# Transformer layer: retention and stick-breaking attention, then PEER product-key expert feed-forward

A Trainium2 kernel in Tile, and a series of changes to it. Each change is traced through the code, then its result is given.

The kernel runs the attention part in three groups of row blocks. In each group, `group` normalizes, projects with split high and low matmuls, interleaves `stick` with `other`, and merges the branches; `tail` then picks the experts while the next group, if there is one, is emitted. The first three blocks fetch expert rows by indirect DMA in `gather`, and the other blocks use a dense matrix that `hot` writes to `d_G`. All these streams are Python generators, and `mixed` fixes the code order of the streams given to it by always advancing the live one with the smallest share of its weight; the loop over `main()` advances `gather`. Tiles come from tags with few slots (`b12`, `t4`, PSUM `b` and others), the scheduler derives the semaphores from tile accesses, and a slot returns when the last access to its tile is done.

## The inputs

The reference program's inputs, by name, type and shape:

~~~text
x: float32 [1, 1024, 1024]
norm_attn: float32 [1, 1024]
w_in: float32 [1, 1024, 6656]
ret_q_norm: float32 [1, 64]
ret_k_norm: float32 [1, 64]
ret_group_norm: float32 [1, 1024]
sb_q_norm: float32 [1, 64]
sb_k_norm: float32 [1, 64]
w_branch_ret: float32 [1, 1024, 1024]
w_branch_sb: float32 [1, 512, 1024]
w_out: float32 [1, 1024, 1024]
norm_ffn: float32 [1, 1024]
peer_w_q: float32 [1, 1024, 2048]
peer_sub_keys_1: float32 [1, 128, 128]
peer_sub_keys_2: float32 [1, 128, 128]
peer_u: float32 [1, 16384, 1024]
peer_v: float32 [1, 16384, 1024]
~~~

## The kernel

This version passes the check below.

~~~python
import math
from contextlib import ExitStack
import concourse.bass as bass
import concourse.tile as tile
from concourse import mybir
from concourse._compat import with_exitstack
F32 = mybir.dt.float32
F32R = mybir.dt.float32r
BF16 = mybir.dt.bfloat16
I32 = mybir.dt.int32
U32 = mybir.dt.uint32
AF = mybir.ActivationFunctionType
OP = mybir.AluOpType
AX = mybir.AxisListType
PSUM = bass.MemoryType.PSUM
DRAM = bass.MemoryType.DRAM
D = 1024
S = 1024
P = 128
KT = D // P
NB = S // P
H = 8
NKEY = 128
TOPK = 16
EPS = 1e-6
NCAND = [TOPK // (a + 1) for a in range(TOPK)]
OFFC = [sum(NCAND[:a]) for a in range(TOPK)]
NC_ALL = sum(NCAND)
PAIRS = [(a, a + 1, NCAND[a]) for a in range(8)] + [(8, 16, 1)]
C_RQ, C_RK, C_RV, C_RG, C_SQ, C_SK, C_SV, C_GA, C_GB = 0, 512, 1024, 2048, 3072, 3584, 4096, 4608, 5632
GROUPS = [(0, 3), (3, 6), (6, 8)]
N_GATHER = 3
def hpos(h):
    u = (h % 2) * 4 + h // 2
    return slice(u * P, (u + 1) * P)
TAIL = 28.0
PACE = [5.5, 3.3]
@with_exitstack
def layer(ctx: ExitStack, tc: tile.TileContext, a: dict, out: bass.AP, dbg=None, stop=None):
    nc = tc.nc
    V, A, G, T, DQ = nc.vector, nc.scalar, nc.gpsimd, nc.tensor, nc.sync
    dram = ctx.enter_context(tc.tile_pool(name="dram", bufs=1, space=DRAM))
    const = ctx.enter_context(tc.tile_pool(name="const", bufs=1))
    gat = ctx.enter_context(tc.tile_pool(name="gat", bufs=1))
    small = ctx.enter_context(tc.tile_pool(name="small", bufs=2))
    def load_const(pool, name, shape, dt=F32):
        t = pool.tile(shape, dt, name="c_" + name)
        DQ.dma_start(t, a[name])
        return t
    def row_bcast(pool, name, n):
        t = pool.tile([P, n], F32, name="b_" + name)
        DQ.dma_start(t, bass.AP(tensor=a[name].tensor, offset=a[name].offset, ap=[[0, P], [1, n]]))
        return t
    ident = load_const(const, "ident", [P, P])
    iota = load_const(const, "iota", [P, P])
    def per_block(name, shape):
        return [dram.tile(shape, F32, name=f"{name}{b}") for b in range(NB)]
    d_sq, d_sk, d_sv = (per_block(n, [P, 512]) for n in ("d_sq", "d_sk", "d_sv"))
    d_rq, d_rk = (per_block(n, [P, 512]) for n in ("d_rq", "d_rk"))
    d_rv, d_x1, d_hn = (per_block(n, [P, D]) for n in ("d_rv", "d_x1", "d_hn"))
    d_sel = per_block("d_sel", [P, 3, P])
    ND = (NB - N_GATHER) * P
    d_hT = [[dram.tile([P, ND], F32, name=f"d_hT{u}_{k}") for k in range(KT)] for u in range(2)]
    d_G = dram.tile([P, P, ND], F32, name="d_G")
    ready = []
    g_idx = [gat.tile([P, P], I32, name=f"g_idx{b}") for b in range(N_GATHER)]
    g_gate = [gat.tile([P, P], F32, name=f"g_gate{b}") for b in range(N_GATHER)]
    SETS = {AF.Exp: "natural_log_exp_and_others", AF.Ln: "natural_log_exp_and_others",
            AF.Silu: "silu_and_others", AF.Sigmoid: "sigmoid_and_others",
            AF.Gelu_apprx_tanh: "gelu_apprx_tanh_and_others"}
    table = {"set": None, "load": None, "since": []}
    order = mybir.DependencyInfo(mybir.DependencyClass.NoSync, mybir.DependencyReason.DATA)
    def act(out, in_, func, **kw):
        s = SETS.get(func)
        if s is not None and s != table["set"]:
            load = A.preload_act_table_set(s)
            for n in table["since"]:
                tc.add_manual_dep(load.ins, n, order, reason="table")
            table.update(set=s, load=load.ins.name, since=[])
        i = A.activation(out=out, in_=in_, func=func, **kw)
        if s is not None:
            tc.add_manual_dep(i.ins, table["load"], order, reason="table")
            table["since"].append(i.ins.name)
        return i
    def rstd_of(ss, n, inv):
        m = small.tile([P, n], F32, name="rs_m")
        y = small.tile([P, n], F32, name="rs_y")
        t = small.tile([P, n], F32, name="rs_t")
        V.tensor_scalar(m, ss, inv, EPS, op0=OP.mult, op1=OP.add)
        act(out=t, in_=m, func=AF.Ln)
        act(out=y, in_=t, func=AF.Exp, scale=-0.5)
        for _ in range(2):
            V.tensor_tensor(t, y, y, op=OP.mult)
            V.tensor_tensor(t, t, m, op=OP.mult)
            V.tensor_scalar(t, t, -0.5, 1.5, op0=OP.mult, op1=OP.add)
            V.tensor_tensor(y, y, t, op=OP.mult)
        return y
    def mm3(o, l, r, start, stop):
        T.matmul(o, l[0], r[0], start=start, stop=False)
        T.matmul(o, l[0], r[1], start=False, stop=False)
        T.matmul(o, l[1], r[0], start=False, stop=stop)
    def mixed(*streams):
        had = [0.0] * len(streams)
        live = set(range(len(streams)))
        while live:
            i = min(live, key=lambda j: (had[j] / streams[j][1], j))
            try:
                c = next(streams[i][0])
            except StopIteration:
                live.discard(i)
                continue
            had[i] += c
            yield c
    def main():
        es = ExitStack()
        cb = es.enter_context(tc.tile_pool(name="cbase", bufs=1))
        hp = es.enter_context(tc.tile_pool(name="heap", bufs=1))
        ps = es.enter_context(tc.tile_pool(name="ps", bufs=1, space=PSUM))
        NW, NB12, NT4 = 2, 6, 9
        def b12(shape, dt=F32, name="b12"):
            return hp.tile(shape, dt, name=name, tag="b12", bufs=NB12)
        def t4(shape, dt=F32, name="t4"):
            return hp.tile(shape, dt, name=name, tag="t4", bufs=NT4)
        def bank(tag="mm"):
            return ps.tile([P, 512], F32, name=tag, tag=tag, bufs={"mm": 2, "b": 3, "z": 2, "c": 1}[tag])
        s_gt = load_const(cb, "s_gt", [P, P])
        s_neg = load_const(cb, "s_neg", [P, P])
        dmask = load_const(cb, "dmask", [P, H, P])
        qdec = load_const(cb, "qdec", [P, 4, P])
        kdec = load_const(cb, "kdec", [P, H])
        cdec = load_const(cb, "cdec", [P, 4])
        g_attn = load_const(cb, "norm_attn", [P, KT])
        g_grp = load_const(cb, "ret_group_norm", [P, H])
        g_sq = load_const(cb, "sb_q_norm2", [P, 1])
        g_sk = load_const(cb, "sb_k_norm2", [P, 1])
        keys = (load_const(cb, "key1T", [P, NKEY]), load_const(cb, "key2T", [P, NKEY]))
        gq = row_bcast(cb, "ret_q_norm", 64)
        gk = row_bcast(cb, "ret_k_norm", 64)
        state = cb.tile([P, 4, P], F32, name="state")
        V.tensor_scalar(g_sq, g_sq, 0.125, None, op0=OP.mult)
        V.tensor_scalar(gk, gk, 0.125, None, op0=OP.mult)
        def split_w(src, kt):
            hi = hp.tile([P, kt, 256], F32R, name="wh", bufs=NW)
            lo = hp.tile([P, kt, 256], F32R, name="wl", bufs=NW)
            sv = src.rearrange("(k p) n -> p k n", p=P)
            for k0 in range(0, kt, 2):
                raw = hp.tile([P, 2, 256], F32, name="wraw", bufs=3)
                DQ.dma_start(raw, sv[:, k0:k0 + 2])
                A.copy(hi[:, k0:k0 + 2], raw)
                V.tensor_sub(lo[:, k0:k0 + 2], raw, hi[:, k0:k0 + 2])
            return hi, lo
        def rms(rows, gain=None):
            nb = len(rows)
            ss = small.tile([P, nb], F32, name="n_ss")
            for i, x in enumerate(rows):
                sq = hp.tile([P, D], BF16, name="n_sq", tag="k2", bufs=2)
                act(out=sq, in_=x, func=AF.Square, accum_out=ss[:, i:i + 1])
            r = rstd_of(ss, nb, 1.0 / D)
            for i, x in enumerate(rows):
                if gain is None:
                    V.tensor_scalar(x, x, r[:, i:i + 1], None, op0=OP.mult)
                else:
                    V.scalar_tensor_tensor(x, x, r[:, i:i + 1], gain, op0=OP.mult, op1=OP.mult)
        def split_T(xs, gain, dst):
            n = len(xs) * P
            for k in range(KT):
                p = bank("b")
                for i, x in enumerate(xs):
                    T.transpose(p[:, i * P:(i + 1) * P], x[:, k * P:(k + 1) * P], ident)
                if gain is None:
                    A.copy(dst[0][:, k], p[:, :n])
                    V.tensor_tensor(dst[1][:, k], p[:, :n], dst[0][:, k], op=OP.subtract)
                else:
                    act(out=dst[0][:, k], in_=p[:, :n], func=AF.Copy, scale=gain[:, k:k + 1])
                    V.scalar_tensor_tensor(dst[1][:, k], p[:, :n], gain[:, k:k + 1], dst[0][:, k],
                                           op0=OP.mult, op1=OP.subtract)
        def rows_w(src, i, w):
            p = bank()
            c = slice(i * P, (i + 1) * P)
            for u in range(2):
                for k in range(KT):
                    mm3(p[:, u * 256:(u + 1) * 256], (src[0][:, k, c], src[1][:, k, c]),
                        (w[u][0][:, k], w[u][1][:, k]), k == 0, k == KT - 1)
            return p
        def cols_w(w, u, src, kt, p, n):
            c = slice(u * P, (u + 1) * P)
            for k in range(kt):
                mm3(p[:, :n], (w[0][:, k, c], w[1][:, k, c]), (src[0][:, k], src[1][:, k]), k == 0, k == kt - 1)
            return p
        def group(b0, b1):
            nb = b1 - b0
            nt = nb * P
            hl = lambda name, kt=KT: [b12([P, kt, nt], F32R, name=f"{name}{u}") for u in range(2)]
            rows = []
            for b in range(b0, b1):
                t = t4([P, D], name="x_in")
                DQ.dma_start(t, a["x"][b * P:(b + 1) * P])
                rows.append(t)
            xnT = hl("xnT")
            rms(rows)
            split_T(rows, g_attn, xnT)
            yield 5.0 * nb
            def win2(col):
                return [split_w(a["w_in"][:, col + c:col + c + 256], KT) for c in (0, 256)]
            def qk(col, dst, gain=None):
                w = win2(col)
                buf = b12([P, 2, nb, 8, 64], name="qk_buf")
                raw, sq = buf[:, 0], buf[:, 1]
                rr = raw.rearrange("p b h d -> p b (h d)")
                for i in range(nb):
                    A.copy(rr[:, i], rows_w(xnT, i, w))
                act(out=sq, in_=raw, func=AF.Square)
                ss = small.tile([P, nb * 8], F32, name="qk_ss")
                V.tensor_reduce(ss, sq.rearrange("p b h d -> p (b h) d"), axis=AX.X, op=OP.add)
                r = rstd_of(ss, nb * 8, 1.0 / 64)
                r3 = raw.rearrange("p b h d -> p (b h) d")
                V.tensor_tensor(r3, r3, r.unsqueeze(2).to_broadcast([P, nb * 8, 64]), op=OP.mult)
                if gain is None:
                    for i in range(nb):
                        DQ.dma_start(dst[b0 + i], rr[:, i])
                    return
                tab = t4([P, 4, nb, 64], name="rope")
                for u, n in enumerate(("cos", "sin")):
                    DQ.dma_start(tab[:, u], a[n][b0 * P:b1 * P].rearrange("(b p) d -> p b d", p=P))
                gb = gain.unsqueeze(1)
                V.tensor_tensor(tab[:, 2], tab[:, 0], gb.to_broadcast([P, nb, 64]), op=OP.mult)
                for lo, hi in ((0, 32), (32, 0)):
                    V.tensor_tensor(tab[:, 3, :, lo:lo + 32], tab[:, 1, :, lo:lo + 32],
                                    gb[:, :, hi:hi + 32].to_broadcast([P, nb, 32]), op=OP.mult)
                for i in range(nb):
                    cs, sn = (tab[:, 2 + u, i].unsqueeze(1).to_broadcast([P, 8, 64]) for u in range(2))
                    G.tensor_tensor(sq[:, i, :, 0:32], raw[:, i, :, 32:64], sn[:, :, 0:32], op=OP.mult)
                    G.tensor_tensor(sq[:, i, :, 32:64], raw[:, i, :, 0:32], sn[:, :, 32:64], op=OP.mult)
                    V.tensor_tensor(raw[:, i], raw[:, i], cs, op=OP.mult)
                    V.tensor_tensor(raw[:, i], raw[:, i], sq[:, i], op=OP.add)
                    DQ.dma_start(dst[b0 + i], rr[:, i])
            def vv(col, dst, c):
                w = win2(col)
                raw = b12([P, nb, 512], name="vv")
                for i in range(nb):
                    A.copy(raw[:, i], rows_w(xnT, i, w))
                    DQ.dma_start(dst[b0 + i][:, c:c + 512], raw[:, i])
            for f in ((qk, C_SQ, d_sq), (qk, C_SK, d_sk), (vv, C_SV, d_sv, 0)):
                f[0](*f[1:])
                yield 5.2 * nb
            sbT = b12([P, 2, 4, nt], F32R, name="sbT")
            y_n = None
            def stick():
                nk = b1
                for pr in range(4):
                    pc = slice(pr * P, (pr + 1) * P)
                    vp = t4([P, nk, P], name="vp")
                    for b in range(nk):
                        DQ.dma_start(vp[:, b], d_sv[b][:, pc])
                    kq = b12([P, 2 * nk * P + 4 * nt], F32R, name="kq")
                    kS = kq[:, 0:2 * nk * P].rearrange("p (h n) -> p h n", h=2)
                    qS = kq[:, 2 * nk * P:].rearrange("p (u h n) -> p u h n", u=2, h=2)
                    for hh in range(2):
                        hc = slice(pr * P + hh * 64, pr * P + hh * 64 + 64)
                        for src, nn, f0, isk in ((d_sk, nk, 0, True), (d_sq, nb, b0, False)):
                            for i0 in range(0, nn, 4):
                                n = min(4, nn - i0)
                                dup = hp.tile([P, 4, 2, 64], F32, name="dup", tag="k2", bufs=2)
                                for i in range(n):
                                    for r in range(2):
                                        DQ.dma_start(dup[:, i, r], src[f0 + i0 + i][:, hc])
                                p = bank("b")
                                for i in range(n):
                                    T.transpose(p[:, i * P:(i + 1) * P], dup[:, i].rearrange("p r d -> p (r d)"), ident)
                                c = slice(i0 * P, (i0 + n) * P)
                                pp = p[:, :n * P]
                                if isk:
                                    act(out=kS[:, hh, c], in_=pp, func=AF.Copy, scale=g_sk[:, 0:1])
                                    V.scalar_tensor_tensor(kS[64:, hh, c], pp[64:], g_sk[64:, 0:1], kS[64:, hh, c],
                                                           op0=OP.mult, op1=OP.subtract)
                                else:
                                    act(out=qS[:, 0, hh, c], in_=pp, func=AF.Copy, scale=g_sq[:, 0:1])
                                    V.scalar_tensor_tensor(qS[:, 1, hh, c], pp, g_sq[:, 0:1], qS[:, 0, hh, c],
                                                           op0=OP.mult, op1=OP.subtract)
                    yield 1.0
                    for i in range(nb):
                        b = b0 + i
                        wd = (b + 1) * P
                        dg = slice(b * P, wd)
                        ts = slice(i * P, (i + 1) * P)
                        wT = []
                        for hh in range(2):
                            zs = t4([P, D], name="zs")
                            l = t4([P, D], name="sl")
                            for c in range(0, wd, 512):
                                e = min(wd, c + 512)
                                z = bank("z")
                                T.matmul(z[:, :e - c], qS[:, 0, hh, ts], kS[:, hh, c:e], start=True, stop=False)
                                T.matmul(z[:, :e - c], qS[:, 1, hh, ts], kS[:, hh, c:e], start=False, stop=True)
                                A.copy(zs[:, c:e], z[:, :e - c])
                            zz, ll = zs[:, :wd], l[:, :wd]
                            act(out=ll, in_=zz, func=AF.Abs)
                            act(out=ll, in_=ll, func=AF.Exp, scale=-1.0)
                            act(out=ll, in_=ll, func=AF.Ln, bias=1.0)
                            V.scalar_tensor_tensor(ll, zz, 0.0, ll, op0=OP.max, op1=OP.add)
                            V.tensor_tensor(l[:, dg], l[:, dg], s_gt, op=OP.mult)
                            V.tensor_tensor_scan(ll[:, ::-1], ll[:, ::-1], ll[:, ::-1], 0.0, op0=OP.add, op1=OP.bypass)
                            V.tensor_tensor(ll, zz, ll, op=OP.subtract)
                            V.tensor_tensor(l[:, dg], l[:, dg], s_neg, op=OP.add)
                            act(out=ll, in_=ll, func=AF.Exp)
                            w = zs.rearrange("p (j t) -> p j t", t=P)
                            for j0 in range(0, b + 1, 4):
                                n = min(4, b + 1 - j0)
                                p = bank("b")
                                for j in range(n):
                                    T.transpose(p[:, j * P:(j + 1) * P], l[:, (j0 + j) * P:(j0 + j + 1) * P], ident)
                                A.copy(w[:, j0:j0 + n], p[:, :n * P].rearrange("p (j t) -> p j t", t=P))
                            wT.append(w)
                        o = bank("c")[:, :P]
                        for j in range(b + 1):
                            for hh in range(2):
                                r = slice(hh * 64, hh * 64 + 64)
                                T.matmul(o[r], vp[:, j, r], wT[hh][:, j], start=j == 0, stop=j == b)
                        A.copy(sbT[:, 0, pr, ts], o)
                        V.tensor_tensor(sbT[:, 1, pr, ts], o, sbT[:, 0, pr, ts], op=OP.subtract)
                        yield 2.0 + 0.3 * (b + 1)
            def other():
                nonlocal y_n
                for f in ((qk, C_RQ, d_rq, gq), (qk, C_RK, d_rk, gk), (vv, C_RV, d_rv, 0),
                          (vv, C_RV + 512, d_rv, 512)):
                    f[0](*f[1:])
                    yield 5.2 * nb
                y_n = []
                for i in range(nb):
                    b = b0 + i
                    rqk = t4([P, 2, 512], name="rqk")
                    rv = t4([P, D], name="rv")
                    DQ.dma_start(rqk[:, 0], d_rq[b])
                    DQ.dma_start(rqk[:, 1], d_rk[b])
                    DQ.dma_start(rv, d_rv[b])
                    rkd = hp.tile([P, H, 64], F32, name="rkd", tag="k2", bufs=2)
                    G.tensor_tensor(rkd, rqk[:, 1].rearrange("p (h d) -> p h d", d=64),
                                    kdec.unsqueeze(2).to_broadcast([P, H, 64]), op=OP.mult)
                    tq = t4([P, 2, 4, P], name="tq")
                    rqT, rkT = tq[:, 0], tq[:, 1]
                    qdT = hp.tile([P, 4, P], F32, name="qdT", tag="k2", bufs=2)
                    for u, dst in ((0, rqT), (1, rkT)):
                        p = bank("b")
                        for r in range(4):
                            T.transpose(p[:, r * P:(r + 1) * P], rqk[:, u, r * P:(r + 1) * P], ident)
                        pv = p.rearrange("p (r t) -> p r t", t=P)
                        A.copy(dst, pv)
                        if b and not u:
                            V.tensor_tensor(qdT, pv, qdec, op=OP.mult)
                    mv = small.tile([P, H, 2], F32, name="mv")
                    sT = t4([P, H, P], name="sT")
                    for e in range(2):
                        r = slice(64 * e, 64 * e + 64)
                        sc = bank("z")
                        for u in range(4):
                            T.matmul(sc[:, u * P:(u + 1) * P], rkT[r, u], rqT[r, u], start=True, stop=True)
                        V.tensor_tensor(sT[:, 4 * e:4 * e + 4], sc.rearrange("p (u t) -> p u t", t=P),
                                        dmask[:, 4 * e:4 * e + 4], op=OP.mult)
                    ys = []
                    for e in range(2):
                        r = slice(64 * e, 64 * e + 64)
                        y = bank("b")
                        ys.append(y)
                        for u in range(4):
                            h = 2 * u + e
                            yo = y[:, u * P:(u + 1) * P]
                            T.matmul(yo, sT[:, 4 * e + u], rv[:, h * P:(h + 1) * P], start=True, stop=not b)
                            if b:
                                T.matmul(yo, qdT[r, u], state[r, u], start=False, stop=True)
                            st = small.tile([P, 6], F32, name="bst", bufs=4)
                            V.bn_stats(st, yo)
                            V.bn_aggr(mv[:, h], st)
                    y_n.append(t4([P, D], name="y_n"))
                    var = small.tile([P, H], F32, name="var")
                    V.tensor_copy(var, mv[:, :, 1])
                    rs = rstd_of(var, H, 1.0)
                    for h in range(H):
                        V.tensor_scalar(y_n[i][:, h * P:(h + 1) * P], ys[h % 2][:, (h // 2) * P:(h // 2 + 1) * P],
                                        mv[:, h, 0:1], rs[:, h:h + 1], op0=OP.subtract, op1=OP.mult)
                    if b < NB - 1:
                        kv = bank("c")
                        for h in range(H):
                            r = slice(64 * (h % 2), 64 * (h % 2) + 64)
                            T.matmul(kv[r, (h // 2) * P:(h // 2 + 1) * P], rkd[:, h], rv[:, h * P:(h + 1) * P],
                                     start=True, stop=True)
                        for r in range(4):
                            kvr = kv[:, r * P:(r + 1) * P]
                            if b == 0:
                                V.tensor_copy(state[:, r], kvr)
                            else:
                                V.scalar_tensor_tensor(state[:, r], state[:, r], cdec[:, r:r + 1], kvr,
                                                       op0=OP.mult, op1=OP.add)
                    yield 8.0
            yield from mixed((stick(), 4 * (1 + nb * (2.3 + 0.3 * b1))), (other(), nb * (4 * 5.2 + 8)))
            mixT = hl("mixT")
            def branch(wsrc, src, kt, gcol, more):
                for d in range(KT):
                    if d % 2 == 0:
                        wg = split_w(a["w_in"][:, gcol + d * P:gcol + d * P + 256], KT)
                        w = split_w(wsrc[:, d * P:d * P + 256], kt)
                    pg = cols_w(wg, d % 2, xnT, KT, bank(), nt)
                    sg = t4([P, nt], name="sig")
                    act(out=sg, in_=pg[:, :nt], func=AF.Sigmoid)
                    pb = cols_w(w, d % 2, src, kt, bank("z"), nt)
                    m0, m1 = (m[:, d] for m in mixT)
                    V.tensor_tensor(sg, sg, pb[:, :nt], op=OP.mult)
                    if more:
                        V.tensor_tensor(sg, sg, m0.bitcast(F32), op=OP.add)
                        V.tensor_tensor(sg, sg, m1.bitcast(F32), op=OP.add)
                    A.copy(m0, sg)
                    G.tensor_tensor(m1, sg, m0, op=OP.subtract)
                    yield 2.6 * nb if more else 1.95 * nb
            yield from branch(a["w_branch_sb"], (sbT[:, 0], sbT[:, 1]), 4, C_GB, False)
            retT = hl("retT")
            for h in range(H):
                if h % 2 == 0:
                    w = split_w(a["w_in"][:, C_RG + h * P:C_RG + h * P + 256], KT)
                p = cols_w(w, h % 2, xnT, KT, bank(), nt)
                sl = t4([P, nt], name="silu")
                act(out=sl, in_=p[:, :nt], func=AF.Silu)
                pt = bank("b")
                for i in range(nb):
                    T.transpose(pt[:, i * P:(i + 1) * P], y_n[i][:, h * P:(h + 1) * P], ident)
                V.scalar_tensor_tensor(sl, pt[:, :nt], g_grp[:, h:h + 1], sl, op0=OP.mult, op1=OP.mult)
                A.copy(retT[0][:, h], sl)
                G.tensor_tensor(retT[1][:, h], sl, retT[0][:, h], op=OP.subtract)
                yield 1.35 * nb
            yield from branch(a["w_branch_ret"], retT, 8, C_GA, True)
            xs = []
            for i in range(nb):
                t = t4([P, D], name="x_in2")
                DQ.dma_start(t, a["x"][(b0 + i) * P:(b0 + i + 1) * P])
                xs.append(t)
            for c in range(0, D, 512):
                w = [split_w(a["w_out"][:, c + u:c + u + 256], KT) for u in (0, 256)]
                for i in range(nb):
                    V.tensor_tensor(xs[i][:, c:c + 512], xs[i][:, c:c + 512], rows_w(mixT, i, w), op=OP.add)
                yield 5.2 * nb
            for i, t in enumerate(xs):
                DQ.dma_start(d_x1[b0 + i], t)
            gf = t4([P, D], name="gf")
            DQ.dma_start(gf, bass.AP(tensor=a["norm_ffn"].tensor, offset=a["norm_ffn"].offset, ap=[[0, P], [1, D]]))
            rms(xs, gf)
            for i, t in enumerate(xs):
                DQ.dma_start(d_hn[b0 + i], t)
            if stop == "base":
                return
            hT = hl("hT")
            split_T(xs, None, hT)
            if b1 > N_GATHER:
                s0 = max(b0, N_GATHER)
                for u in range(2):
                    for k in range(KT):
                        DQ.dma_start(d_hT[u][k][:, (s0 - N_GATHER) * P:(b1 - N_GATHER) * P],
                                     hT[u][:, k, (s0 - b0) * P:].bitcast(F32))
            yield 3.0 * nb
            val = t4([P, nb, 2, H, TOPK], name="val")
            ind = t4([P, nb, 2, H, TOPK], U32, name="ind")
            for q in range(2 * H):
                if q % 2 == 0:
                    w = split_w(a["peer_w_q"][:, q * P:q * P + 256], KT)
                qT = hp.tile([P, nt], F32, name="qT", bufs=2)
                A.copy(qT, cols_w(w, q % 2, hT, KT, bank(), nt)[:, :nt])
                p = bank("z")
                for i in range(nb):
                    T.matmul(p[:, i * P:(i + 1) * P], qT[:, i * P:(i + 1) * P], keys[q % 2], start=True, stop=True)
                for i in range(nb):
                    sc = p[:, i * P:(i + 1) * P]
                    v = val[:, i, q % 2, q // 2]
                    x = ind[:, i, q % 2, q // 2]
                    rest = small.tile([P, NKEY], F32, name="rest")
                    V.max(out=v[:, 0:8], in_=sc)
                    V.max_index(out=x[:, 0:8], in_max=v[:, 0:8], in_values=sc)
                    V.match_replace(out=rest, in_to_replace=v[:, 0:8], in_values=sc, imm_value=-3e38)
                    V.max(out=v[:, 8:16], in_=rest)
                    V.max_index(out=x[:, 8:16], in_max=v[:, 8:16], in_values=rest)
                yield 1.55 * nb
            def tail():
                indf = t4([P, nb, 2, H, TOPK], name="indf")
                V.tensor_copy(indf.rearrange("p b u h k -> p (b u h k)"), ind.rearrange("p b u h k -> p (b u h k)"))
                for i in range(nb):
                    b = b0 + i
                    cc = t4([P, 2, H, NC_ALL], name="cand")
                    cs, ci = cc[:, 0], cc[:, 1]
                    v1, v2 = val[:, i, 0], val[:, i, 1]
                    x1, x2 = indf[:, i, 0], indf[:, i, 1]
                    for k0, k1, n in PAIRS:
                        o = slice(OFFC[k0], OFFC[k0] + n * (k1 - k0))
                        if k1 - k0 == 1:
                            e = (v1[:, :, k0:k1].to_broadcast([P, H, n]), v2[:, :, 0:n])
                            f = (x1[:, :, k0:k1].to_broadcast([P, H, n]), x2[:, :, 0:n])
                        else:
                            e = (v1[:, :, k0:k1], v2[:, :, 0:1].to_broadcast([P, H, k1 - k0]))
                            f = (x1[:, :, k0:k1], x2[:, :, 0:1].to_broadcast([P, H, k1 - k0]))
                        V.tensor_tensor(cs[:, :, o], e[0], e[1], op=OP.add)
                        V.scalar_tensor_tensor(ci[:, :, o], f[0], float(NKEY), f[1], op0=OP.mult, op1=OP.add)
                    ts = small.tile([P, H, TOPK], F32, name="ts", bufs=1)
                    pos = small.tile([P, H, TOPK], U32, name="pos", bufs=1)
                    for h in range(H):
                        rest = small.tile([P, NC_ALL], F32, name="rest2")
                        V.max(out=ts[:, h, 0:8], in_=cs[:, h])
                        V.max_index(out=pos[:, h, 0:8], in_max=ts[:, h, 0:8], in_values=cs[:, h])
                        V.match_replace(out=rest, in_to_replace=ts[:, h, 0:8], in_values=cs[:, h], imm_value=-3e38)
                        V.max(out=ts[:, h, 8:16], in_=rest)
                        V.max_index(out=pos[:, h, 8:16], in_max=ts[:, h, 8:16], in_values=rest)
                    gt = small.tile([P, H, TOPK], F32, name="gt", bufs=1)
                    sm = small.tile([P, H], F32, name="sm")
                    V.tensor_tensor(gt, ts, ts[:, :, 0:1].to_broadcast([P, H, TOPK]), op=OP.subtract)
                    act(out=gt, in_=gt, func=AF.Exp)
                    V.tensor_reduce(sm, gt, axis=AX.X, op=OP.add)
                    V.reciprocal(sm, sm)
                    gg = g_gate[b] if b < N_GATHER else gt.rearrange("p h k -> p (h k)")
                    V.tensor_tensor(gg.rearrange("p (h k) -> p h k", k=TOPK), gt,
                                    sm.unsqueeze(2).to_broadcast([P, H, TOPK]), op=OP.mult)
                    posf = small.tile([P, H, TOPK], F32, name="posf", bufs=1)
                    V.tensor_copy(posf, pos)
                    idx = small.tile([P, H, TOPK], F32, name="idx", bufs=1)
                    eq = small.tile([P, NC_ALL], F32, name="eq")
                    yield 10.0
                    for h in range(H):
                        for k in range(TOPK):
                            V.scalar_tensor_tensor(eq, iota[:, 0:NC_ALL], posf[:, h, k:k + 1], ci[:, h],
                                                   op0=OP.is_equal, op1=OP.mult, accum_out=idx[:, h, k:k + 1])
                        if h % 2:
                            yield 4.0
                    if b < N_GATHER:
                        V.tensor_copy(g_idx[b], idx.rearrange("p h k -> p (h k)"))
                        ready.append(b)
                        yield 2.0
                        continue
                    ii = small.tile([P, 2, P], I32, name="ii", bufs=1)
                    V.tensor_copy(ii[:, 0], idx.rearrange("p h k -> p (h k)"))
                    V.tensor_single_scalar(ii[:, 1], ii[:, 0], NKEY - 1, op=OP.bitwise_and)
                    V.tensor_single_scalar(ii[:, 0], ii[:, 0], 7, op=OP.logical_shift_right)
                    jf = small.tile([P, 2, P], F32, name="jf", bufs=1)
                    V.tensor_copy(jf, ii)
                    p = bank("b")
                    T.transpose(p[:, 0:P], jf[:, 0], ident)
                    T.transpose(p[:, P:2 * P], jf[:, 1], ident)
                    T.transpose(p[:, 2 * P:3 * P], gg, ident)
                    sl = small.tile([P, 3, P], F32, name="sl3", bufs=1)
                    A.copy(sl, p[:, 0:3 * P].rearrange("p (u t) -> p u t", t=P))
                    DQ.dma_start(d_sel[b], sl)
                    yield 2.0
            tails.append(tail())
        def hot(b0, b1, tb, stage_of, bank_of, sel_of, o1_of, o2_of):
            for b in range(b0, b1):
                sel = sel_of()
                DQ.dma_start(sel, d_sel[b])
                for s0 in range(0, P, tb):
                    stage = stage_of()
                    for t0 in range(s0, s0 + tb, 8):
                        o2 = o2_of()
                        if t0 // 8 % 2:
                            for u in range(8):
                                act(out=o2[:, u], in_=iota, func=AF.Abs, scale=-1.0, bias=sel[:, 1, t0 + u:t0 + u + 1])
                            act(out=o2, in_=o2, func=AF.Relu, scale=-1.0, bias=1.0)
                        else:
                            V.tensor_tensor(o2, iota.unsqueeze(1).to_broadcast([P, 8, P]),
                                            sel[:, 1, t0:t0 + 8].unsqueeze(2).to_broadcast([P, 8, P]), op=OP.is_equal)
                        for h0 in (0, 4):
                            p = bank_of()
                            o1 = o1_of()
                            for u in range(4):
                                t = t0 + h0 + u
                                V.tensor_scalar(o1[:, u], iota, sel[:, 0, t:t + 1], sel[:, 2, t:t + 1],
                                                op0=OP.is_equal, op1=OP.mult)
                                T.matmul(p[:, u * P:(u + 1) * P], o2[:, h0 + u], o1[:, u], start=True, stop=True)
                            A.copy(stage[:, :, t0 - s0 + h0:t0 - s0 + h0 + 4], p.rearrange("p (u i) -> p i u", i=P))
                        yield 2.4
                    at = (b - N_GATHER) * P + s0
                    DQ.dma_start(d_G[:, :, at:at + tb].rearrange("i j t -> j i t"), stage)
        def early_hot(b0, b1):
            return hot(max(b0, N_GATHER), b1, 16, lambda: hp.tile([P, P, 16], F32, name="stage", bufs=1), lambda: bank("b"),
                       lambda: t4([P, 3, P], name="sel"),
                       lambda: hp.tile([P, 4, P], F32, name="o1", tag="k2", bufs=2),
                       lambda: t4([P, 8, P], name="o2"))
        tails = []
        for gi, (b0, b1) in enumerate(GROUPS):
            streams = [(group(b0, b1), 149.0 * (b1 - b0))]
            if gi:
                k0, k1 = GROUPS[gi - 1]
                def behind(t):
                    yield from t
                    if stop is None:
                        yield from early_hot(k0, k1)
                streams.append((behind(tails.pop()), TAIL * (k1 - k0) + 38.4 * max(0, k1 - max(k0, N_GATHER))))
            yield from mixed(*streams)
        if tails:
            yield from tails.pop()
        es.close()
        if stop in ("base", "route"):
            return
        with ExitStack() as g:
            kp = g.enter_context(tc.tile_pool(name="dk", bufs=1))
            nbd = NB - N_GATHER
            CH = 4
            TH = ND // 2 if ND > 512 else ND
            hT = [kp.tile([P, KT, ND], F32R, name=f"dhT{u}") for u in range(2)]
            for k in range(KT):
                for u in range(2):
                    DQ.dma_start(hT[u][:, k].bitcast(F32), d_hT[u][k])
            y = kp.tile([P, nbd, D], F32, name="y")
            for b in range(nbd):
                DQ.dma_start(y[:, b], d_x1[N_GATHER + b])
            with ExitStack() as g2:
                work = g2.enter_context(tc.tile_pool(name="ohw", bufs=2))
                stp = g2.enter_context(tc.tile_pool(name="ohs", bufs=2))
                ps = g2.enter_context(tc.tile_pool(name="ohp", bufs=4, space=PSUM))
                yield from hot(max(GROUPS[-1][0], N_GATHER), NB, 64, lambda: stp.tile([P, P, 64], F32, name="stage"),
                               lambda: ps.tile([P, 512], F32, name="oh"), lambda: stp.tile([P, 3, P], F32, name="sel"),
                               lambda: work.tile([P, 4, P], F32, name="o1"), lambda: work.tile([P, 8, P], F32, name="o2"))
            up = g.enter_context(tc.tile_pool(name="du", bufs=2))
            ps = g.enter_context(tc.tile_pool(name="dps", bufs=2, space=PSUM))
            yield "dense"
            g.enter_context(tc.manual_schedule(engines={mybir.EngineType.Pool}))
            def acts(c):
                ur = up.tile([P, KT, P], F32, name="ur")
                uh = up.tile([P, KT, P], F32R, name="uh")
                ul = up.tile([P, KT, P], F32R, name="ul")
                DQ.dma_start(ur, a["peer_uT"][c])
                A.copy(uh, ur)
                G.tensor_sub(ul, ur, uh)
                vr = up.tile([P, D], F32, name="vr")
                vh = up.tile([P, D], F32R, name="vh", bufs=CH + 1)
                vl = up.tile([P, D], F32R, name="vl", bufs=CH + 1)
                DQ.dma_start(vr, a["peer_v"][c * P:(c + 1) * P])
                A.copy(vh, vr)
                G.tensor_sub(vl, vr, vh)
                gg = up.tile([P, ND], F32, name="gg")
                DQ.dma_start(gg, d_G[c])
                ga = up.tile([P, ND], F32, name="ga", bufs=1)
                ah = up.tile([P, ND], F32R, name="ah", bufs=CH + 1)
                al = up.tile([P, ND], F32R, name="al", bufs=CH + 1)
                p = ps.tile([P, 1024], F32, name="h")
                for k in range(KT):
                    for j, t0 in enumerate(range(0, ND, TH)):
                        mm3(p[:, j * 512:j * 512 + TH], (uh[:, k], ul[:, k]),
                            (hT[0][:, k, t0:t0 + TH], hT[1][:, k, t0:t0 + TH]), k == 0, k == KT - 1)
                for j, t0 in enumerate(range(0, ND, TH)):
                    act(out=ga[:, t0:t0 + TH], in_=p[:, j * 512:j * 512 + TH], func=AF.Gelu_apprx_tanh)
                V.tensor_tensor(ga, ga, gg, op=OP.mult)
                A.copy(ah, ga)
                G.tensor_tensor(al, ga, ah, op=OP.subtract)
                return ah, al, vh, vl
            def outs(parts):
                for b in range(nbd):
                    bs = slice(b * P, (b + 1) * P)
                    for f in range(2):
                        p = ps.tile([P, 512], F32, name="yo", bufs=4)
                        ds = slice(f * 512, f * 512 + 512)
                        for u, (ah, al, vh, vl) in enumerate(parts):
                            mm3(p, (ah[:, bs], al[:, bs]), (vh[:, ds], vl[:, ds]), u == 0, u == len(parts) - 1)
                        V.tensor_tensor(y[:, b, ds], y[:, b, ds], p, op=OP.add)
            parts = []
            for c in range(NKEY):
                new = acts(c)
                yield 1.3 * nbd
                if len(parts) == CH:
                    outs(parts)
                    parts = []
                    yield 1.3 * nbd * CH
                parts.append(new)
            outs(parts)
            for b in range(nbd):
                DQ.dma_start(out[(N_GATHER + b) * P:(N_GATHER + b + 1) * P], y[:, b])
            yield 0.0
    def gather():
        def rows(tab, b, s):
            t = gat.tile([P, D], F32, name="row", bufs=4)
            G.indirect_dma_start(out=t, out_offset=None, in_=tab,
                                 in_offset=bass.IndirectOffsetOnAxis(ap=g_idx[b][:, s:s + 1], axis=0))
            return t
        for b in range(N_GATHER):
            x = gat.tile([P, D], F32, name="g_hn", tag="g_x")
            DQ.dma_start(x, d_hn[b])
            h = gat.tile([P, P], F32, name="g_h")
            for s in range(P):
                t = rows(a["peer_u"], b, s)
                V.scalar_tensor_tensor(t, t, 1.0, x, op0=OP.mult, op1=OP.mult, accum_out=h[:, s:s + 1])
                yield
            act(out=h, in_=h, func=AF.Gelu_apprx_tanh)
            V.tensor_tensor(h, h, g_gate[b], op=OP.mult)
            acc = gat.tile([P, D], F32, name="g_acc", tag="g_x")
            DQ.dma_start(acc, d_x1[b])
            for s in range(P):
                t = rows(a["peer_v"], b, s)
                V.scalar_tensor_tensor(acc, t, h[:, s:s + 1], acc, op0=OP.mult, op1=OP.add)
                yield
            DQ.dma_start(out[b * P:(b + 1) * P], acc)
    side = gather()
    due = 0.0
    at = 0
    phase = 0
    for cost in main():
        if cost == "dense":
            phase = 1
            continue
        due = due + cost if ready else 0.0
        while due > PACE[phase] and at // (2 * P) in ready:
            due -= PACE[phase]
            at += 1
            next(side, None)
    if stop is None:
        for _ in side:
            pass
    if dbg:
        for nm, t in (("d_sq", d_sq), ("d_sk", d_sk), ("d_sv", d_sv), ("d_rq", d_rq), ("d_rk", d_rk), ("d_rv", d_rv),
                      ("x1", d_x1), ("hn", d_hn)):
            for b in range(NB):
                if nm in dbg:
                    DQ.dma_start(dbg[nm][b * P:(b + 1) * P], t[b])
def host_arrays(inp):
    import numpy as np
    f = np.float32
    c = np.ascontiguousarray
    r = {}
    r["x"] = inp["x"][0]
    r["w_in"] = inp["w_in"][0]
    for n in ("w_branch_ret", "w_branch_sb", "w_out", "peer_w_q"):
        r[n] = inp[n][0]
    r["norm_attn"] = c(inp["norm_attn"][0].reshape(KT, P).T)
    r["norm_ffn"] = inp["norm_ffn"][0]
    r["ret_group_norm"] = c(inp["ret_group_norm"][0].reshape(H, P).T)
    for n in ("sb_q_norm", "sb_k_norm"):
        r[n + "2"] = c(np.concatenate([inp[n][0], inp[n][0]]).reshape(P, 1))
    for n in ("ret_q_norm", "ret_k_norm"):
        r[n] = inp[n][0]
    r["key1T"] = c(inp["peer_sub_keys_1"][0].T)
    r["key2T"] = c(inp["peer_sub_keys_2"][0].T)
    r["peer_uT"] = c(inp["peer_u"][0].reshape(NKEY, P, KT, P).transpose(0, 3, 2, 1))
    r["peer_u"] = inp["peer_u"][0]
    r["peer_v"] = inp["peer_v"][0]
    i = np.arange(P)
    r["ident"] = np.eye(P, dtype=f)
    r["s_gt"] = (i[:, None] > i[None, :]).astype(f)
    r["iota"] = c(np.broadcast_to(i.astype(f), (P, P)))
    r["s_neg"] = np.where(i[:, None] > i[None, :], 0, -1e30).astype(f)
    lg = np.log1p(-np.exp2(-5.0 - np.arange(H)))
    df = i[None, :] - i[:, None]
    dm = np.where(df[:, None] >= 0, np.exp(lg[None, :, None] * np.maximum(df, 0)[:, None]), 0)
    r["dmask"] = c(dm[:, [0, 2, 4, 6, 1, 3, 5, 7]].astype(f))
    qd = np.exp(lg[:, None] * (i + 1.0)[None])
    r["qdec"] = c(np.repeat(qd.reshape(4, 2, P).transpose(1, 0, 2), 64, axis=0).astype(f))
    r["kdec"] = c(np.exp(lg[None, :] * (P - 1.0 - i)[:, None]).astype(f))
    r["cdec"] = c(np.repeat(np.exp(lg * P).reshape(4, 2).T, 64, axis=0).astype(f))
    fr = (10000.0 ** (-np.arange(32, dtype=f) / f(32))).astype(f)
    ang = (np.arange(S, dtype=f)[:, None] * fr[None]).astype(np.float64)
    co, si = np.cos(ang), np.sin(ang)
    r["cos"] = c(np.concatenate([co, co], 1).astype(f))
    r["sin"] = c(np.concatenate([-si, si], 1).astype(f))
    return r
def kernel(**inputs):
    import numpy as np
    import concourse.bacc as bacc
    from concourse.bass_utils import run_bass_kernel_spmd
    nc = bacc.Bacc("TRN2", target_bir_lowering=False, num_devices=1)
    arrays, aps = {}, {}
    for name, v in host_arrays(inputs).items():
        v = np.ascontiguousarray(v)
        arrays["in_" + name] = v
        aps[name] = nc.dram_tensor("in_" + name, v.shape, mybir.dt.from_np(v.dtype), kind="ExternalInput").ap()
    out = nc.dram_tensor("out_dram", (S, D), F32, kind="ExternalOutput").ap()
    with tile.TileContext(nc) as tc:
        layer(tc, aps, out)
    r = run_bass_kernel_spmd(nc, [arrays], core_ids=[0])
    return r.results[0]["out_dram"].reshape(1, S, D)
~~~

## The check

Each version is built for the chip and then run in the instruction-level simulator with its race detector on. The run must end, and the outputs must be finite and agree with the reference within bounds. A version can fail by a data race (a PSUM bank conflict among them), a semaphore race, a deadlock, NaN or inf, wrong values, a read of memory that it has not written, or a refusal by the build. The simulator fills memory that was never written with NaN and refuses most reads of bytes that still belong to an earlier tile. Tile gives a tile its slot at its first write; tiles of one tag take their slots in the order in which the code first writes them, while other ready work may be reordered; a deadlock over slots is found when the kernel is built.

## Change 1, to the kernel above

~~~diff
--- before.py
+++ after.py
@@ -116,7 +116,7 @@
         cb = es.enter_context(tc.tile_pool(name="cbase", bufs=1))
         hp = es.enter_context(tc.tile_pool(name="heap", bufs=1))
         ps = es.enter_context(tc.tile_pool(name="ps", bufs=1, space=PSUM))
-        NW, NB12, NT4 = 2, 6, 9
+        NW, NB12, NT4 = 2, 7, 8
         def b12(shape, dt=F32, name="b12"):
             return hp.tile(shape, dt, name=name, tag="b12", bufs=NB12)
         def t4(shape, dt=F32, name="t4"):
@@ -227,13 +227,14 @@
                 for lo, hi in ((0, 32), (32, 0)):
                     V.tensor_tensor(tab[:, 3, :, lo:lo + 32], tab[:, 1, :, lo:lo + 32],
                                     gb[:, :, hi:hi + 32].to_broadcast([P, nb, 32]), op=OP.mult)
+                o = b12([P, nb, 8, 64], name="qk_o")
                 for i in range(nb):
                     cs, sn = (tab[:, 2 + u, i].unsqueeze(1).to_broadcast([P, 8, 64]) for u in range(2))
+                    V.tensor_tensor(o[:, i], raw[:, i], cs, op=OP.mult)
                     G.tensor_tensor(sq[:, i, :, 0:32], raw[:, i, :, 32:64], sn[:, :, 0:32], op=OP.mult)
                     G.tensor_tensor(sq[:, i, :, 32:64], raw[:, i, :, 0:32], sn[:, :, 32:64], op=OP.mult)
-                    V.tensor_tensor(raw[:, i], raw[:, i], cs, op=OP.mult)
-                    V.tensor_tensor(raw[:, i], raw[:, i], sq[:, i], op=OP.add)
-                    DQ.dma_start(dst[b0 + i], rr[:, i])
+                    V.tensor_tensor(o[:, i], o[:, i], sq[:, i], op=OP.add)
+                    DQ.dma_start(dst[b0 + i], o[:, i].rearrange("p h d -> p (h d)"))
             def vv(col, dst, c):
                 w = win2(col)
                 raw = b12([P, nb, 512], name="vv")
@@ -252,9 +253,8 @@
                     vp = t4([P, nk, P], name="vp")
                     for b in range(nk):
                         DQ.dma_start(vp[:, b], d_sv[b][:, pc])
-                    kq = b12([P, 2 * nk * P + 4 * nt], F32R, name="kq")
-                    kS = kq[:, 0:2 * nk * P].rearrange("p (h n) -> p h n", h=2)
-                    qS = kq[:, 2 * nk * P:].rearrange("p (u h n) -> p u h n", u=2, h=2)
+                    kS = b12([P, 2, nk * P], F32R, name="kS")
+                    qS = b12([P, 2, 2, nt], F32R, name="qS")
                     for hh in range(2):
                         hc = slice(pr * P + hh * 64, pr * P + hh * 64 + 64)
                         for src, nn, f0, isk in ((d_sk, nk, 0, True), (d_sq, nb, b0, False)):
@@ -571,7 +571,7 @@
                     at = (b - N_GATHER) * P + s0
                     DQ.dma_start(d_G[:, :, at:at + tb].rearrange("i j t -> j i t"), stage)
         def early_hot(b0, b1):
-            return hot(max(b0, N_GATHER), b1, 16, lambda: hp.tile([P, P, 16], F32, name="stage", bufs=1), lambda: bank("b"),
+            return hot(max(b0, N_GATHER), b1, 16, lambda: b12([P, P, 16], name="stage"), lambda: bank("b"),
                        lambda: t4([P, 3, P], name="sel"),
                        lambda: hp.tile([P, 4, P], F32, name="o1", tag="k2", bufs=2),
                        lambda: t4([P, 8, P], name="o2"))
~~~

The change splits `kq` into `kS` and `qS`, writes the rotary result to a new tile `qk_o`, moves `stage` of `early_hot` into tag `b12`, and sets `NB12` to 7 and `NT4` to 8. Two things are to be checked: whether seven `b12` slots serve every interleaving of `stick`, `other` and `early_hot` without a circular wait, and whether eight `t4` slots cover the tiles live together.

`qk`, `vv` and the setup of one `pr` contain no `yield`. Beside `stick`, the live `b12` tiles are two `xnT`, `sbT`, `kS`, `qS`, `qk_buf` and `qk_o`: seven. `early_hot` has blocks only beside the third group. Its first `stage` follows `tail`'s 84 of 199.2, so `group` has yielded at least 125.6 of 298; less 41.2 and the 38 of `stick`, `other` has yielded over 41.6, its four projections. That leaves 5 + 1 tiles. Later, two each of `xnT`, `mixT`, `retT` and one `stage` make seven. A tag's first writes keep code order, so the earliest unfinished one always finds a slot.

In `t4`, `tail` holds at most three: `val`, `indf`, `cand`. `group` holds at most five. The last `stick` step has `vp`, two `zs`, one `sl` and one `y_n` (in the second group its share is 42.2/53.2 against 70.4/86.4 for `other`); the third `other` block, after `stick`, has two `y_n` and three of `rqk`, `rv`, `tq`, `sT`. Five and three are eight. `heap` stays at 161 KiB: +12, −4, −8.

Verdict: it passes the check.

Result: the version passed the check.

## Change 2, to the kernel above

~~~diff
--- before.py
+++ after.py
@@ -526,7 +526,7 @@
                     if b < N_GATHER:
                         V.tensor_copy(g_idx[b], idx.rearrange("p h k -> p (h k)"))
                         ready.append(b)
-                        yield 2.0
+                        yield 15.0
                         continue
                     ii = small.tile([P, 2, P], I32, name="ii", bufs=1)
                     V.tensor_copy(ii[:, 0], idx.rearrange("p h k -> p (h k)"))
@@ -541,7 +541,7 @@
                     sl = small.tile([P, 3, P], F32, name="sl3", bufs=1)
                     A.copy(sl, p[:, 0:3 * P].rearrange("p (u t) -> p u t", t=P))
                     DQ.dma_start(d_sel[b], sl)
-                    yield 2.0
+                    yield 15.0
             tails.append(tail())
         def hot(b0, b1, tb, stage_of, bank_of, sel_of, o1_of, o2_of):
             for b in range(b0, b1):
~~~

The change raises the cost that `tail` yields at the end of each block from 2.0 to 15.0, which alters how `mixed` interleaves the streams and how `due` grows. Two things are to be checked: whether the new order of first writes to `t4` tiles lets every slot be released, and whether each gather step is still emitted after its `g_idx` and `g_gate` are written.

`t4` has nine slots. The `tail` stream holds three at most: `val`, `ind`, `indf`, then `val`, `indf` and one `cand`; in `early_hot` it holds `sel` and `o2`. `group` holds five at most. The last `stick` step has `vp`, two `zs`, one `sl` and one `y_n`; the third `other` block has two `y_n` and three of `rqk`, `rv`, `tq`, `sT`. The order of those steps belongs to the inner `mixed`, which the costs of `tail` do not enter. So eight tiles are live at most, wherever the outer `mixed` cuts. First writes of the tag keep code order, and the earliest unfinished one always finds a slot.

`ready.append(b)` stands after the write of `gg`, which is `g_gate[b]`, and after `V.tensor_copy(g_idx[b], ...)`. Each block takes 256 calls of `next(side, None)`, and each call is made only while `at // (2 * P) in ready`. A larger `due` emits more calls at once, but none for a block outside `ready`. At 768 the quotient 3 is never in `ready`, and the final loop drains `side` after `main`.

Verdict: it passes the check.

Result: the version passed the check.

## Change 3, to the kernel above

~~~diff
--- before.py
+++ after.py
@@ -116,7 +116,7 @@
         cb = es.enter_context(tc.tile_pool(name="cbase", bufs=1))
         hp = es.enter_context(tc.tile_pool(name="heap", bufs=1))
         ps = es.enter_context(tc.tile_pool(name="ps", bufs=1, space=PSUM))
-        NW, NB12, NT4 = 2, 6, 9
+        NW, NB12, NT4 = 2, 6, 11
         def b12(shape, dt=F32, name="b12"):
             return hp.tile(shape, dt, name=name, tag="b12", bufs=NB12)
         def t4(shape, dt=F32, name="t4"):
@@ -571,7 +571,7 @@
                     at = (b - N_GATHER) * P + s0
                     DQ.dma_start(d_G[:, :, at:at + tb].rearrange("i j t -> j i t"), stage)
         def early_hot(b0, b1):
-            return hot(max(b0, N_GATHER), b1, 16, lambda: hp.tile([P, P, 16], F32, name="stage", bufs=1), lambda: bank("b"),
+            return hot(max(b0, N_GATHER), b1, 16, lambda: b12([P, P, 16], name="stage"), lambda: bank("b"),
                        lambda: t4([P, 3, P], name="sel"),
                        lambda: hp.tile([P, 4, P], F32, name="o1", tag="k2", bufs=2),
                        lambda: t4([P, 8, P], name="o2"))
~~~

The change raises `NT4` from 9 to 11 and takes the `stage` tile of `early_hot` from tag `b12`, still with six slots, instead of its own single buffer. Two things are to be checked: whether six `b12` slots hold `stage` beside the tiles of `group` without a circular wait, and whether the `heap` pool still fits in SBUF with the two added `t4` slots.

Beside the third group, `group` weighs 149·2 = 298 and `behind` 84 + 115.2 = 199.2. `group` has yielded 168 before its `silu` loop; the seventh `stage` opens at 84 + 6·4.8 = 112.8. The shares are 0.564 and 0.566, so h = 0 is emitted first and writes `retT`. When this `stage` asks for a slot, two each of `xnT`, `mixT` and `retT` hold all six.

Its first write is the `A.copy` out of `p`. Both `p` of that step keep their `b` banks, a `p` of the next step takes the third, and the fourth `p` waits. The `pt` of h = 2 queues behind it in tag `b`, so `retT[0][:, 2]` is never written. Every `pb` of the `w_branch_ret` branch reads all eight columns of `retT`, and its unread `w` of d = 0 keeps one of two `wh` slots; that of d = 2 can only take the other. The last read of `xnT`, at d = 7, is never reached; `retT` and `mixT` are read later still. The circle is closed.

The pool does fit: two `t4` slots add 8 KiB, and the dropped `stage` buffer was 128·16·4 = 8 KiB.

Verdict: it deadlocks.

Result: the version deadlocked.

~~~text
DeadlockException: Deadlock detected!
Tile row_17774 (needed by I-17777, InstDMACopy from kernel.py::671) is waiting for a slot of tag 'row' (without tag= or offset=, a tile's tag is its name) of pool 'gat' (bufs=4); all of that tag's slots are held by row_17430, row_17519, row_17556, row_17654.
Tile g_hn_23960 (needed by I-23961, InstDMACopy from kernel.py::676) is waiting for a slot of tag 'g_x' of pool 'gat' (bufs=1); all of that tag's slots are held by g_acc_17428.
Tile stage_16555 (needed by I-16568, InstTensorCopy from kernel.py::569) is waiting for a slot of tag 'b12' of pool 'heap' (bufs=6); all of that tag's slots are held by mixT0_15764, mixT1_15765, retT0_16500, retT1_16501, xnT0_12408, xnT1_12409.
[cut]
~~~

## Change 4, on top of change 1

~~~diff
--- before.py
+++ after.py
@@ -116,7 +116,7 @@
         cb = es.enter_context(tc.tile_pool(name="cbase", bufs=1))
         hp = es.enter_context(tc.tile_pool(name="heap", bufs=1))
         ps = es.enter_context(tc.tile_pool(name="ps", bufs=1, space=PSUM))
-        NW, NB12, NT4 = 2, 7, 8
+        NW, NB12, NT4 = 2, 6, 11
         def b12(shape, dt=F32, name="b12"):
             return hp.tile(shape, dt, name=name, tag="b12", bufs=NB12)
         def t4(shape, dt=F32, name="t4"):
@@ -227,14 +227,13 @@
                 for lo, hi in ((0, 32), (32, 0)):
                     V.tensor_tensor(tab[:, 3, :, lo:lo + 32], tab[:, 1, :, lo:lo + 32],
                                     gb[:, :, hi:hi + 32].to_broadcast([P, nb, 32]), op=OP.mult)
-                o = b12([P, nb, 8, 64], name="qk_o")
                 for i in range(nb):
                     cs, sn = (tab[:, 2 + u, i].unsqueeze(1).to_broadcast([P, 8, 64]) for u in range(2))
-                    V.tensor_tensor(o[:, i], raw[:, i], cs, op=OP.mult)
                     G.tensor_tensor(sq[:, i, :, 0:32], raw[:, i, :, 32:64], sn[:, :, 0:32], op=OP.mult)
                     G.tensor_tensor(sq[:, i, :, 32:64], raw[:, i, :, 0:32], sn[:, :, 32:64], op=OP.mult)
-                    V.tensor_tensor(o[:, i], o[:, i], sq[:, i], op=OP.add)
-                    DQ.dma_start(dst[b0 + i], o[:, i].rearrange("p h d -> p (h d)"))
+                    V.tensor_tensor(raw[:, i], raw[:, i], cs, op=OP.mult)
+                    V.tensor_tensor(raw[:, i], raw[:, i], sq[:, i], op=OP.add)
+                    DQ.dma_start(dst[b0 + i], rr[:, i])
             def vv(col, dst, c):
                 w = win2(col)
                 raw = b12([P, nb, 512], name="vv")
~~~

The change returns the rotary step of `qk` to working in place in `raw`, dropping `qk_o`, and sets `NB12` to 6 and `NT4` to 11. Two things are to be checked: whether both `G.tensor_tensor` reads of `raw[:, i]` precede its overwrite, and whether six `b12` slots serve `kS`, `qS`, `stage` and the tiles of `group` without a circular wait.

Both `G.tensor_tensor` lines read halves of `raw[:, i]` and write `sq`, the other half of `buf`. `V.tensor_tensor(raw[:, i], raw[:, i], cs, op=OP.mult)` comes after them in the code, and the tracked write-after-read makes VectorE wait for GpSimd. The rotary step is right.

Beside `stick`, two `xnT`, `sbT`, `kS`, `qS` and one `qk_buf` or `vv` fill six slots exactly. In the third group's `silu` loop, two each of `xnT`, `mixT` and `retT` fill them again while `early_hot` is running. That loop opens at share 168/298 = 0.564 and the seventh `stage` at 112.8/199.2 = 0.566, after h = 0 has written `retT`.

The `stage` waits for a seventh slot. Its `A.copy` lines cannot drain `p`, so three `p` hold the three `b` banks and a fourth waits. The `pt` of h = 2 is behind that one, and column 2 of `retT` stays unwritten. The `w_branch_ret` branch needs all eight columns for each `pb`; its first `w` never leaves the two-slot `wh` and the `w` of d = 2 can only take the other slot, so the d = 7 read that would release `xnT` never comes. `stage` waits on `xnT`, and `xnT` on `stage`.

Verdict: it deadlocks.

Result: the version deadlocked.

~~~text
DeadlockException: Deadlock detected!
Tile row_17786 (needed by I-17789, InstDMACopy from kernel.py::670) is waiting for a slot of tag 'row' (without tag= or offset=, a tile's tag is its name) of pool 'gat' (bufs=4); all of that tag's slots are held by row_17442, row_17531, row_17568, row_17666.
Tile g_hn_23972 (needed by I-23973, InstDMACopy from kernel.py::675) is waiting for a slot of tag 'g_x' of pool 'gat' (bufs=1); all of that tag's slots are held by g_acc_17440.
Tile stage_16567 (needed by I-16580, InstTensorCopy from kernel.py::568) is waiting for a slot of tag 'b12' of pool 'heap' (bufs=6); all of that tag's slots are held by mixT0_15776, mixT1_15777, retT0_16512, retT1_16513, xnT0_12416, xnT1_12417.
[cut]
~~~

## Change 5, to the kernel above

~~~diff
--- before.py
+++ after.py
@@ -252,9 +252,8 @@
                     vp = t4([P, nk, P], name="vp")
                     for b in range(nk):
                         DQ.dma_start(vp[:, b], d_sv[b][:, pc])
-                    kq = b12([P, 2 * nk * P + 4 * nt], F32R, name="kq")
-                    kS = kq[:, 0:2 * nk * P].rearrange("p (h n) -> p h n", h=2)
-                    qS = kq[:, 2 * nk * P:].rearrange("p (u h n) -> p u h n", u=2, h=2)
+                    kS = b12([P, 2, nk * P], F32R, name="kS")
+                    qS = b12([P, 2, 2, nt], F32R, name="qS")
                     for hh in range(2):
                         hc = slice(pr * P + hh * 64, pr * P + hh * 64 + 64)
                         for src, nn, f0, isk in ((d_sk, nk, 0, True), (d_sq, nb, b0, False)):
~~~

The change replaces the single `kq` tile, with its two views, by separate `b12` tiles `kS` and `qS`, leaving `NB12` at 6. Two things are to be checked: whether `kS` and `qS` keep the shapes and indexing that the writes and matmuls of `stick` use, and whether six `b12` slots serve both beside `xnT`, `sbT`, `qk_buf` and `vv` without a circular wait.

`kS` is `[P, 2, nk * P]` and `qS` is `[P, 2, 2, nt]`, the shapes that the two views of `kq` had. The `act` lines fill `kS[:, hh, c]` over all `nk` blocks and `qS[:, 0, hh, c]` over `nb`; the subtractions then write `kS[64:, hh, c]` and `qS[:, 1, hh, c]`. The matmuls read `kS[:, hh, c:e]` with e ≤ (b + 1)·128 ≤ nk·128 and `ts` inside `nt`, so all that is read is written. The tiles take at most 8 KiB and 6 KiB of a 12 KiB slot.

`qk` and `vv` contain no `yield`, so only one `qk_buf` or `vv` is open at a time. The next `pr` writes `kS` after the last matmul on the old one. Beside `stick` the live tiles are two `xnT`, `sbT`, `kS`, `qS` and that buffer: six. The first branch has two `xnT`, `sbT` and two `mixT`: five. The `silu` loop and second branch have two each of `xnT`, `mixT`, `retT`: six. `stage` has its own buffer. First writes of a tag keep code order, so the earliest unfinished one always has a slot and no wait closes a circle.

Verdict: it passes the check.

Result: the version passed the check.
